# A change to a kernel

A Trainium2 kernel in Tile for eight cores. Each change is traced through the code before it is run; then its result is given, and at the end why.

## The inputs

From the reference program:

~~~python
D_MODEL = 1024
BATCH = 1
SEQ = 2048
DEPTH = 1
CHUNK = 64
LRU_WIDTH = 512
LRU_HEADS = 8
LRU_HEAD_DIM = LRU_WIDTH // LRU_HEADS
LRU_CONV_WIDTH = 4
LRU_C = 8.0
GMLP_WIDTH = 512
GMLP_GROUPS = 4
GMLP_GROUP_DIM = GMLP_WIDTH // GMLP_GROUPS
GMLP_BLOCK = 128
MIX_WIDTH = LRU_WIDTH + GMLP_WIDTH
IN_COLS = 2 * LRU_WIDTH + 2 * GMLP_WIDTH
D_FF = 3 * D_MODEL
FFN_CONV_WIDTH = 3
N_MOD = 6
EPS = 1e-6
kernel_name = "hybrid_rglru_gmlp_convffn_block"
_first_inputs = setup_float32
_narrow_inputs = setup_float32
~~~

The reference program's inputs, by name, type and shape, before any split over the cores:

~~~text
x: bfloat16 [1, 2048, 1024]
c: bfloat16 [1, 1024]
w_ada: bfloat16 [1, 1024, 6144]
b_ada: bfloat16 [1, 6144]
g_mix_pre: bfloat16 [1, 1024]
g_mix_post: bfloat16 [1, 1024]
w_in: bfloat16 [1, 1024, 2048]
conv_w: bfloat16 [1, 4, 512]
conv_b: bfloat16 [1, 512]
w_rgate: bfloat16 [1, 8, 64, 64]
b_rgate: bfloat16 [1, 8, 64]
w_igate: bfloat16 [1, 8, 64, 64]
b_igate: bfloat16 [1, 8, 64]
lru_a: bfloat16 [1, 512]
v_norm_g: bfloat16 [1, 512]
v_norm_b: bfloat16 [1, 512]
w_spatial: bfloat16 [1, 4, 128, 128]
b_spatial: bfloat16 [1, 4, 128]
g_lru_out: bfloat16 [1, 512]
g_gmlp_out: bfloat16 [1, 512]
w_out: bfloat16 [1, 1024, 1024]
g_ffn_pre: bfloat16 [1, 1024]
g_ffn_post: bfloat16 [1, 1024]
w_up: bfloat16 [1, 1024, 6144]
ffn_conv_w: bfloat16 [1, 3, 6144]
ffn_conv_b: bfloat16 [1, 6144]
w_down: bfloat16 [1, 3072, 1024]
~~~

## The kernel

This version passes the check below. Parts that the changes do not touch are left out, as marked.

~~~python
import contextlib
from concourse import bass, mybir
from concourse.libnrt import (
    TRN2_NUM_CORES_PER_NODE,
    PhysicalAddress,
    get_dma_mask_from_physical,
    logical_to_physical_core_id,
)
from concourse.masks import make_identity
AF = mybir.ActivationFunctionType
OP = mybir.AluOpType
F32 = mybir.dt.float32
BF = mybir.dt.bfloat16
AX = mybir.AxisListType
ET = mybir.EngineType
EPS = 1e-6
ALL8 = ("core_a", "core_b", "hbm")
EARLY = 8
def input_shard_spec():
    return {"c": (None, ALL8), "w_ada": (None, ALL8, None)}
def kernel(tc, ins, outs):
    nc = tc.nc
    ins = {k: v[:] for k, v in ins.items()}
    out = outs[0][:][0]
    x = ins["x"][0]
    groups = [list(range(8))]
    w_in, w_out, w_up, w_down = (ins[k][0] for k in ("w_in", "w_out", "w_up", "w_down"))
    w_ada = ins["w_ada"][0]
    sync_dep = mybir.DependencyInfo(mybir.DependencyClass.Sync, mybir.DependencyReason.DATA)
    with (
        tc.sbuf_pool(name="const", bufs=1) as cp,
        tc.sbuf_pool(name="ring", bufs=8) as wp,
        tc.sbuf_pool(name="work", bufs=2) as tp,
        tc.psum_pool(name="ps", bufs=8) as pp,
        contextlib.ExitStack() as stack,
        tc.manual_schedule(engines={ET.PE, ET.Activation, ET.DVE, ET.Pool, ET.SP}),
    ):
        mp = stack.enter_context(tc.sbuf_pool(name="mid", bufs=1))
        def ps(shape=(128, 512), dt=F32):
            return pp.tile(list(shape), dt, tag="ps", name="ps")
        def rows(ap):
            return ap.flatten().rearrange("(r p) -> r p", p=128)
        V, A, P, T = nc.vector, nc.scalar, nc.gpsimd, nc.tensor
        flight = []
        def stream(dst, src, after=None):
            d = nc.sync.dma_start(out=dst, in_=src)
            if len(flight) >= 3:
                tc.add_manual_dep(d.ins, flight[-3], sync_dep, reason="bounded queue")
            if after is not None:
                tc.add_manual_dep(d.ins, after, sync_dep, reason="after a send")
            flight.append(d.ins.name)
        def kmaj(w, c0, after=None, nm="wk"):
            t = wp.tile([128, 8, 512], BF, tag="w", name=nm)
            src = w[:, c0 : c0 + 512].rearrange("(k p) c -> p k c", p=128)
            stream(t[:, 0:4, :], src[:, 0:4, :])
            stream(t[:, 4:8, :], src[:, 4:8, :], after)
            return t
        def rmaj(w, r0, after=None, nm="wr"):
            t = wp.tile([128, 4, 1024], BF, tag="w", name=nm)
            src = w[r0 : r0 + 512, :].rearrange("(k p) c -> p k c", p=128)
            stream(t[:, 0:2, :], src[:, 0:2, :])
            stream(t[:, 2:4, :], src[:, 2:4, :], after)
            return t
        ones = cp.tile([128, 512], BF, name="ones")
        V.memset(ones[:], 1.0)
        la = cp.tile([128, 4], BF, name="la")
        A.dma_start(out=la[:], in_=ins["lru_a"][0].rearrange("(b p) -> p b", p=128))
        dum = cp.tile([128, 1], F32, name="dum")
        A.activation(dum[:], ones[:, 0:1], AF.Tanh)
        c_t = cp.tile([128, 1], BF, name="c_t")
        nc.sync.dma_start(out=c_t[:], in_=ins["c"].rearrange("a p -> p a"))
        ada01 = mp.tile([128, 2048], BF, tag="m4a", name="ada01")
        nc.sync.dma_start(out=ada01[:, 0:1024], in_=w_ada[:, 0:1024])
        xb = cp.tile([128, 2, 1024], BF, name="xb")
        xh = mp.tile([4, 1024], BF, name="xh")
        spid = nc.sync.partition_id()
        nc.sync.dma_start(out=xh[:], in_=x[bass.ds((spid * 256 + 2044) % 2048, 4), :])
        for t in (1, 0):
            nc.sync.dma_start(out=xb[:, t, :], in_=x[bass.ds(spid * 256 + t * 128, 128), :])
        nc.sync.dma_start(out=ada01[:, 1024:2048], in_=w_ada[:, 1024:2048])
        def rowset(names, eng, nm):
            n = sum(k for _, k in names)
            t = mp.tile([n, 128], BF, name=nm)
            off, pos = {}, 0
            for name, k in names:
                eng.dma_start(out=t[pos : pos + k, :], in_=rows(ins[name]))
                off[name] = pos
                pos += k
            return t, off
        pE, offE = rowset(
            [("b_ada", 48), ("g_mix_pre", 8), ("conv_w", 16), ("conv_b", 4), ("b_rgate", 4), ("b_igate", 4)], P, "pE"
        )
        parts, everys = [], []
        for i, n in enumerate((16, 8, 24)):
            parts.append(cp.tile([128, n], F32, name=f"part{i}"))
            everys.append(cp.tile([128, 8, n], F32, name=f"every{i}"))
        class Gather:
            def __init__(self, dst, name):
                self.dst = dst
                self.ctx = tc.collective(replica_groups=groups, shared_outs=[dst], sems=1, stream=name)
                self.cc = self.ctx.__enter__()
            def send(self, src):
                cc = self.cc
                (recv,) = cc.sems
                inc = cc.remote_dma_broadcast_einops(self.dst, src, remote_sem=recv, repeat="R p f -> S p R f")
                cc.wait_inc(recv, inc, acquire=[self.dst])
                self.ctx.__exit__(None, None, None)
        x_mod0 = Gather(everys[0][:], "mod0")
        ident = cp.tile([128, 128], BF, name="ident")
        make_identity(nc, ident[:])
        mhalf = cp.tile([128, 2], F32, name="mhalf")
        V.memset(mhalf[:], -0.5)
        mrow = cp.tile([128, 8], F32, name="mrow")
        V.memset(mrow[:], 1.0)
        V.memset(mrow[:, 0:1], 0.0)
        cA = cp.tile([128, 4, 9], F32, name="cA")
        cH = cp.tile([128, 4, 9], F32, name="cH")
        V.memset(cA[:], 0.0)
        V.memset(cH[:], 0.0)
        hall = cp.tile([128, 9, 16], BF, name="hall")
        V.memset(hall[:, 0, :], 0.0)
        wg = []
        for nm in ("w_rgate", "w_igate"):
            t = cp.tile([128, 4, 128], BF, name="bd_" + nm)
            V.memset(t[:], 0.0)
            wg.append(t)
        zeros = mp.tile([128, 256], F32, name="zeros")
        V.memset(zeros[:], 0.0)
        vpid = V.partition_id()
        mask = cp.tile([128, 1], F32, name="mask")
        V.tensor_copy(out=mask[:], in_=mrow[:, bass.ds(vpid, 1)])
        def tiny(nm, n=1, p=128, bufs=2):
            return tp.tile([p, n], F32, tag=nm, name=nm, bufs=bufs)
        def pw(dst, src):
            n = src.shape[-1]
            P.tensor_tensor(out=dst, in0=src, in1=mhalf[: src.shape[0], 0:n], op=OP.pow)
        def keep_busy(n):
            pw_ = ps()
            for _ in range(n):
                T.matmul(pw_[:], lhsT=ones[:, 0:128], rhs=ones[:], start=True, stop=True)
        keep_busy(10)
        cth = cp.tile([128, 1], F32, name="cth")
        A.activation(cth[:], c_t[:], AF.Tanh, scale=0.5)
        chalf = cp.tile([128, 1], F32, name="chalf")
        V.tensor_scalar(out=chalf[:], in0=c_t[:], scalar1=0.5, scalar2=None, op0=OP.mult)
        cact = cp.tile([128, 1], BF, name="cact")
        V.scalar_tensor_tensor(out=cact[:], in0=cth[:], scalar=1.0, in1=chalf[:], op0=OP.add, op1=OP.mult)
        def mod_mm(pm, src, b0, b1):
            for b in range(b0, b1):
                T.matmul(pm[:, b : b + 1], lhsT=src[:, b * 128 : (b + 1) * 128], rhs=cact[:], start=True, stop=True)
# ... lines 151 to 155 left out
        ab = cp.tile([128, 4], F32, name="ab")
        e = cp.tile([128, 4], F32, name="e")
        d = cp.tile([128, 4], F32, name="d")
        s = cp.tile([128, 4], F32, name="s")
        s2 = cp.tile([128, 4], F32, name="s2")
        acc = cp.tile([128, 4], F32, name="acc")
        relu = cp.tile([128, 4], F32, name="relu")
        sp = cp.tile([128, 4], F32, name="sp")
        sp2 = cp.tile([128, 4], F32, name="sp2")
        spm4 = cp.tile([128, 4], F32, name="spm4")
        def softplus():
# ... lines 167 to 181 left out
            )
            yield V.tensor_scalar(out=sp2[:], in0=sp[:], scalar1=2.0, scalar2=None, op0=OP.mult)
            yield V.tensor_scalar(out=spm4[:], in0=sp[:], scalar1=-4.0, scalar2=None, op0=OP.mult)
        soft = softplus()
        def step(n):
            for _ in range(n):
                next(soft, None)
        xn = mp.tile([128, 2, 1024], BF, tag="m4b", name="xn")
        scr = tp.tile([128, 1024], BF, tag="scq", name="scq")
        xhs = mp.tile([4, 1024], BF, name="xhs")
        sah, sch, rh = tiny("sah"), tiny("sch"), tiny("rh")
        A.activation(ab[:], la[:], AF.Abs)
        A.activation(e[:], ab[:], AF.Exp, scale=-1.0)
        step(8)
        A.activation(xhs[:], xh[:], AF.Square, accum_out=sah[0:4])
        V.tensor_scalar(out=sch[0:4], in0=sah[0:4], scalar1=1024 * EPS, scalar2=None, op0=OP.add)
        pw(rh[0:4], sch[0:4])
        rx = {}
        sums = {t: (tiny("sa"), tiny("sb"), tiny("sc"), tiny("r")) for t in (1, 0)}
        for t in (1, 0):
            sa, sb, sc, r = sums[t]
            A.activation(scr[:, 0:512], xb[:, t, 0:512], AF.Square, accum_out=sa[:])
            V.scalar_tensor_tensor(
                out=scr[:, 512:1024], in0=xb[:, t, 512:1024], scalar=1.0, in1=xb[:, t, 512:1024],
                op0=OP.mult, op1=OP.mult, accum_out=sb[:],
            )
            step(1)
            V.tensor_scalar(out=sc[:], in0=sb[:], scalar1=sa[:], scalar2=1024 * EPS, op0=OP.add, op1=OP.add)
            pw(r[:], sc[:])
            rx[t] = r
            if t == 1:
                V.tensor_scalar(
                    out=xhs[:], in0=xh[:], scalar1=rh[0:4], scalar2=32.0, op0=OP.mult, op1=OP.mult
                )
        p0_copy = A.copy(parts[0][:], pm0[:, 0:16]).ins.name
        x_mod0.send(parts[0][:])
        x_mod1 = Gather(everys[1][:], "mod1")
        V.tensor_scalar(out=xn[:, 1, :], in0=xb[:, 1, :], scalar1=rx[1][:], scalar2=32.0, op0=OP.mult, op1=OP.mult)
        V.tensor_scalar(out=xn[:, 0, :], in0=xb[:, 0, :], scalar1=rx[0][:], scalar2=32.0, op0=OP.mult, op1=OP.mult)
        cE = cp.tile([128, 84], F32, name="cE")
        ptE = ps((128, 84), BF)
        banks = [ps((128, 3, 260), BF) for _ in range(3)]
        def bank(k, lo, hi):
            return banks[k // 3][:, k % 3, lo:hi]
        def transp(t):
            for k in range(8):
                T.transpose(bank(k, 4 + t * 128, 132 + t * 128), xn[:, t, k * 128 : (k + 1) * 128], ident[:])
        for k in range(8):
            T.transpose(bank(k, 0, 4), xhs[:, k * 128 : (k + 1) * 128], ident[0:4, 0:4])
        transp(1)
        T.transpose(ptE[:], pE[:], ident[0:84, 0:84])
        sh1 = cp.tile([128, 16], F32, name="sh1")
        V.tensor_reduce(out=sh1[:], in_=everys[0][:].rearrange("p r f -> p f r"), axis=AX.X, op=OP.add)
        V.tensor_copy(out=cE[:], in_=ptE[:])
        def colE(name, i=0, n=1):
            return cE[:, offE[name] + i : offE[name] + i + n]
        keep_busy(1)
        transp(0)
        keep_busy(2)
        dconv = mp.tile([128, 4, 4, 128], BF, name="dconv")
        def diag(b, eng):
            for k in range(4):
                w = colE("conv_w", 4 * k + b)
                if eng is V:
                    V.tensor_scalar(out=dconv[:, b, k, :], in0=ident[:], scalar1=w, scalar2=None, op0=OP.mult)
                else:
                    A.activation(dconv[:, b, k, :], ident[:], AF.Copy, scale=w)
        S1 = cp.tile([128, 8], F32, name="S1")
        V.tensor_tensor(out=sh1[:], in0=sh1[:], in1=colE("b_ada", 0, 16), op=OP.add)
        V.scalar_tensor_tensor(
            out=S1[:], in0=sh1[:, 8:16], scalar=1.0, in1=colE("g_mix_pre", 0, 8), op0=OP.add, op1=OP.mult
        )
        hT = mp.tile([128, 8, 288], BF, name="hT")
        def modulate(eng, dst, src, k, S, sh):
            if eng is V:
                V.tensor_scalar(
                    out=dst, in0=src, scalar1=S[:, k : k + 1], scalar2=sh[:, k : k + 1], op0=OP.mult, op1=OP.add
                )
            else:
                A.activation(dst, src, AF.Identity, scale=S[:, k : k + 1], bias=sh[:, k : k + 1])
        KORD = (0, 3, 1, 2, 4, 5, 6, 7)
# ... lines 263 to 266 left out
        hb = cp.tile([128, 8], F32, name="hb")
        V.tensor_scalar(out=hb[:], in0=colE("b_rgate", 0, 8), scalar1=0.5, scalar2=None, op0=OP.mult)
# ... lines 269 to 271 left out
        win = {}
        t = wp.tile([128, 8, 512], BF, tag="w", name="win0")
# ... lines 274 to 277 left out
        win[0] = t
# ... lines 279 to 282 left out
        ada2 = mp.tile([128, 1024], BF, name="ada2")
        stream(ada2[:], w_ada[:, 2048:3072])
        win[3] = kmaj(w_in, 1536, None, "win3")
        win[2] = kmaj(w_in, 1024, None, "win2")
        win[1] = kmaj(w_in, 512, None, "win1")
        wout = {}
        wout[0] = rmaj(w_out, 0, None, "wout0")
        wsp = mp.tile([128, 4, 128], BF, name="wsp")
        P.dma_start(out=wsp[:], in_=ins["w_spatial"][0].rearrange("g i j -> i g j"))
        vnb = mp.tile([128, 512], BF, name="vnb")
        P.dma_start(out=vnb[:], in_=ins["v_norm_b"].broadcast_to([128, 512]))
        bsp = mp.tile([1, 512], BF, name="bsp")
        P.dma_start(out=bsp[:], in_=ins["b_spatial"].rearrange("a g i -> a (g i)"))
# ... lines 296 to 299 left out
        pb = mp.tile([96, 128], BF, name="pb")
        pc = mp.tile([96, 128], BF, name="pc")
        fcw = rows(ins["ffn_conv_w"])
        P.dma_start(out=pb[:], in_=fcw[0:96, :])
        P.dma_start(out=pc[0:48, :], in_=fcw[96:144, :])
        P.dma_start(out=pc[48:96, :], in_=rows(ins["ffn_conv_b"]))
        av = mp.tile([128, 4, 256], F32, name="av")
        qv = mp.tile([128, 4, 256], F32, name="qv")
        hl = mp.tile([128, 4, 256], F32, name="hl")
        Ac = mp.tile([128, 4, 256], F32, name="Ac")
        carry = cp.tile([128, 2, 4], F32, name="carry")
        pz, zbs, pxs, xcbs, pgs, tis = {}, {}, {}, {}, {}, {}
        def z_mm(b, lo=0, hi=8):
            if lo == 0:
                pz[b] = ps((128, 259))
            for k in KORD[lo:hi]:
                T.matmul(
                    pz[b][:], lhsT=win[0][:, k, b * 128 : (b + 1) * 128], rhs=hT[:, k, 29:288],
                    start=(k == 0), stop=(k == 7),
                )
        def z_out(b):
            zbs[b] = tp.tile([128, 259], BF, tag="zb", name="zb", bufs=3)
            V.tensor_copy(out=zbs[b][:], in_=pz[b][:])
            V.tensor_scalar(out=zbs[b][:, 0:3], in0=zbs[b][:, 0:3], scalar1=mask[:], scalar2=None, op0=OP.mult)
        def conv_mm(b):
            pxs[b] = ps((128, 256))
            for k in range(4):
                T.matmul(
                    pxs[b][:], lhsT=dconv[:, b, k, :], rhs=zbs[b][:, k : k + 256], start=(k == 0), stop=(k == 3)
                )
        def conv_out(b):
            xcbs[b] = tp.tile([128, 256], BF, tag="xcb", name="xcb", bufs=4)
            V.tensor_scalar(out=xcbs[b][:], in0=pxs[b][:], scalar1=colE("conv_b", b), scalar2=None, op0=OP.add)
        def gates_mm(b):
            pgs[b] = ps((128, 2, 256))
            for i in range(2):
                T.matmul(pgs[b][:, i, :], lhsT=wg[i][:, b, :], rhs=xcbs[b][:], start=True, stop=True)
        def gate_act(b):
            tr = pgs[b][:, 0, :]
            A.activation(hl[:, b, :], pgs[b][:, 1, :], AF.Tanh, scale=0.5, bias=hb[:, 4 + b : 5 + b])
            A.activation(tr, tr, AF.Tanh, scale=0.5, bias=hb[:, b : b + 1])
            A.activation(av[:, b, :], tr, AF.Exp, scale=spm4[:, b : b + 1], bias=spm4[:, b : b + 1])
            A.activation(qv[:, b, :], tr, AF.Tanh, scale=sp2[:, b : b + 1], bias=sp2[:, b : b + 1])
        def gate_in(b):
            V.scalar_tensor_tensor(
                out=hl[:, b, :], in0=hl[:, b, :], scalar=1.0, in1=xcbs[b][:], op0=OP.add, op1=OP.mult
            )
        def gate_vec(b):
            V.scalar_tensor_tensor(
                out=hl[:, b, :], in0=av[:, b, :], scalar=1.0, in1=hl[:, b, :], op0=OP.add, op1=OP.mult
            )
        def decay_scan(b):
            V.tensor_tensor_scan(
                out=Ac[:, b, :], data0=av[:, b, :], data1=zeros[:], initial=1.0, op0=OP.mult, op1=OP.add
            )
        uT = mp.tile([128, 2, 4, 128], BF, name="uT")
        gT = mp.tile([128, 2, 4, 128], BF, name="gT")
        vn = mp.tile([128, 2, 512], BF, name="vn")
        pv, pu, pg = {}, {}, {}
        def v_mm(t, k0=0, k1=8):
            if k0 == 0:
                pv[t] = ps()
            for k in range(k0, k1):
                T.matmul(
                    pv[t][:], lhsT=hT[:, k, 32 + t * 128 : 160 + t * 128], rhs=win[3][:, k, :],
                    start=(k == 0), stop=(k == 7),
                )
        def c_mm(dst, t, w):
            dst[t] = ps((128, 4, 128))
            for b in range(4):
                for k in range(8):
                    T.matmul(
                        dst[t][:, b, :], lhsT=w[:, k, b * 128 : (b + 1) * 128],
                        rhs=hT[:, k, 32 + t * 128 : 160 + t * 128], start=(k == 0), stop=(k == 7),
                    )
        def colL(name, i=0, n=1):
            return cL[:, offL[name] + i : offL[name] + i + n]
        wsT = mp.tile([128, 4, 128], BF, name="wsT")
        Tb = mp.tile([128, 4, 128], F32, name="Tb")
        cL = cp.tile([128, 36], F32, name="cL")
        fcol = cp.tile([128, 192], F32, name="fcol")
        call = cp.tile([128, 8, 8], F32, name="call")
        z_mm(0)
        z_mm(1)
        z_out(0)
        z_mm(2, 0, 4)
        conv_mm(0)
        z_out(1)
        conv_out(0)
        z_mm(2, 4, 8)
        gates_mm(0)
        conv_mm(1)
        gate_act(0)
        diag(3, V)
        conv_out(1)
        z_mm(3, 0, 4)
        gates_mm(1)
        z_out(2)
# ... lines 398 to 420 left out
        V.tensor_copy(out=parts[1][:], in_=pm1[:, 0:8])
# ... lines 422 to 428 left out
        V.tensor_copy(out=wsT[:], in_=ptW[:])
# ... lines 430 to 433 left out
        V.tensor_copy(out=cL[:], in_=ptL[:])
# ... lines 435 to 437 left out
        for b in range(0, 4, 2):
            A.activation(qv[:, b : b + 2, :], qv[:, b : b + 2, :], AF.Sqrt, scale=0.25)
        A.copy(fcol[:], pt[:])
        V.tensor_copy(out=carry[:, 0, :], in_=Ac[:, :, 255])
        pT = ps((128, 4, 128))
        for g in range(4):
            T.matmul(pT[:, g, :], lhsT=vnb[:, g * 128 : (g + 1) * 128], rhs=wsT[:, g, :], start=True, stop=False)
            T.matmul(pT[:, g, :], lhsT=ones[0:1, 0:128], rhs=bsp[:, g * 128 : (g + 1) * 128], start=False, stop=True)
        c_mm(pu, 1, win[2])
        v_mm(0)
        def bx(b):
            V.tensor_tensor(out=hl[:, b, :], in0=hl[:, b, :], in1=qv[:, b, :], op=OP.mult)
        def state_scan(b):
            V.tensor_tensor_scan(
                out=hl[:, b, :], data0=av[:, b, :], data1=hl[:, b, :], initial=0.0, op0=OP.mult, op1=OP.add
            )
        bx(0)
        bx(1)
        state_scan(0)
        bx(2)
        state_scan(1)
        bx(3)
        state_scan(2)
        state_scan(3)
        h_copy = V.tensor_copy(out=carry[:, 1, :], in_=hl[:, :, 255]).ins.name
        c_mm(pg, 1, win[1])
        c_mm(pu, 0, win[2])
        c_mm(pg, 0, win[1])
        gcs = {}
        def mod_cols(i, b0, n, name):
            m = cp.tile([128, n], F32, name=name)
            V.tensor_reduce(out=m[:], in_=everys[i][:].rearrange("p r f -> p f r"), axis=AX.X, op=OP.add)
            V.tensor_tensor(out=m[:], in0=m[:], in1=colE("b_ada", b0, n), op=OP.add)
            return m
        def gate_cols(nm, m):
            gcs[nm] = cp.tile([128, 8], BF, name="gc" + nm)
            V.scalar_tensor_tensor(
                out=gcs[nm][:], in0=m, scalar=32.0, in1=colL(nm, 0, 8), op0=OP.mult, op1=OP.mult
            )
        def gate_rows(nm, G):
            for half in range(2):
                pG = ps()
                for k in range(4):
                    kk = half * 4 + k
                    T.matmul(
                        pG[:, k * 128 : (k + 1) * 128], lhsT=gcs[nm][:, kk : kk + 1].broadcast_to([128, 128]),
                        rhs=ident[:], start=True, stop=True,
                    )
                A.copy(G[:, half * 512 : (half + 1) * 512], pG[:])
        gv, mv, rvs = {}, {}, {}
        def v_stats(t):
            gv[t] = tp.tile([128, 512], F32, tag="gv", name="gv")
            A.activation(gv[t][:], pv[t][:], AF.Gelu_apprx_tanh)
            st = tp.tile([128, 6], F32, tag="st", name="st")
            V.bn_stats(out=st[:], in_=gv[t][:])
            mv[t] = tp.tile([128, 2], F32, tag="mv", name="mv")
            V.bn_aggr(out=mv[t][:], in_=st[:])
            ve = tiny("ve")
            V.tensor_scalar(out=ve[:], in0=mv[t][:, 1:2], scalar1=EPS, scalar2=None, op0=OP.add)
            rvs[t] = tiny("rv")
            pw(rvs[t][:], ve[:])
        def v_norm(t):
            V.tensor_scalar(
                out=vn[:, t, :], in0=gv[t][:], scalar1=mv[t][:, 0:1], scalar2=rvs[t][:], op0=OP.subtract, op1=OP.mult
            )
        yb = mp.tile([128, 8, 2, 128], BF, tag="m4b", name="yb")
        ysq = mp.tile([128, 8, 2, 128], BF, tag="m4a", name="ysq")
        hin = cp.tile([128, 4], F32, name="hin")
        sms = {}
        def gmlp_mm(t):
            sms[t] = ps((128, 4, 128))
            for g in range(4):
                T.matmul(
                    sms[t][:, g, :], lhsT=vn[:, t, g * 128 : (g + 1) * 128], rhs=wsT[:, g, :], start=True, stop=True
                )
        def gmlp(t):
            sm = tp.tile([128, 4, 128], BF, tag="h", name="sm")
            for g in range(4):
                V.scalar_tensor_tensor(
                    out=sm[:, g, :], in0=sms[t][:, g, :], scalar=colL("v_norm_g", g), in1=Tb[:, g, :],
                    op0=OP.mult, op1=OP.add,
                )
            V.tensor_tensor(out=yb[:, 4:8, t, :], in0=sm[:], in1=uT[:, t], op=OP.mult)
            A.activation(ysq[:, 4:8, t, :], yb[:, 4:8, t, :], AF.Square)
        def lru_out(t):
            h = tp.tile([128, 4, 128], BF, tag="h", name="h")
            for b in range(4):
                V.scalar_tensor_tensor(
                    out=h[:, b, :], in0=Ac[:, b, t * 128 : t * 128 + 128], scalar=hin[:, b : b + 1],
                    in1=hl[:, b, t * 128 : t * 128 + 128], op0=OP.mult, op1=OP.add,
                )
            V.tensor_tensor(out=yb[:, 0:4, t, :], in0=h[:], in1=gT[:, t], op=OP.mult)
            A.activation(ysq[:, 0:4, t, :], yb[:, 0:4, t, :], AF.Square)
        x_carry.send(carry[:].rearrange("p a b -> p (a b)"))
        x_mod2 = Gather(everys[2][:], "mod2")
        wout[1] = rmaj(w_out, 512, h_copy, "wout1")
        ada35 = wp.tile([128, 3072], BF, tag="w", name="ada35")
        stream(ada35[:], w_ada[:, 3072:6144])
        wup = {}
        for j in range(6):
            for q in range(2):
                wup[j, q] = kmaj(w_up, q * 3072 + j * 512, None, "wup")
        wdn = [rmaj(w_down, j * 512, None, "wdn") for j in range(6)]
        def row_scale(eng, part, b):
            g = colL(("g_lru_out", "g_gmlp_out")[part], b)
            if eng is V:
                V.tensor_scalar(out=wout[part][:, b, :], in0=wout[part][:, b, :], scalar1=g, scalar2=None, op0=OP.mult)
            else:
                A.activation(wout[part][:, b, :], wout[part][:, b, :], AF.Copy, scale=g)
        v_stats(1)
        A.activation(gT[:, 1], pg[1][:], AF.Gelu_apprx_tanh)
        A.activation(uT[:, 1], pu[1][:], AF.Gelu_apprx_tanh)
        row_scale(A, 0, 0)
        row_scale(A, 0, 1)
        A.copy(Tb[:], pT[:])
        v_norm(1)
        cS = cp.tile([128, 4, 9], F32, name="cS")
        V.tensor_copy(out=cA[:, :, 1:9], in_=call[:, :, 0:4].rearrange("p r b -> p b r"))
        V.tensor_copy(out=cH[:, :, 1:9], in_=call[:, :, 4:8].rearrange("p r b -> p b r"))
        def fl(t):
            return t[:].rearrange("p b r -> p (b r)")
        V.tensor_tensor_scan(out=fl(cS), data0=fl(cA), data1=fl(cH), initial=0.0, op0=OP.mult, op1=OP.add)
        V.tensor_copy(out=hin[:].unsqueeze(2), in_=cS[:, :, bass.ds(vpid, 1)])
        gmlp_mm(1)
        row_scale(A, 0, 2)
        lru_out(1)
        row_scale(V, 0, 3)
        gmlp(1)
        v_stats(0)
        A.activation(uT[:, 0], pu[0][:], AF.Gelu_apprx_tanh)
        A.activation(gT[:, 0], pg[0][:], AF.Gelu_apprx_tanh)
        for b in range(4):
            row_scale(V, 1, b)
        md1 = mod_cols(1, 16, 8, "md1")
        gate_cols("g_mix_post", md1[:])
        x2 = cp.tile([128, 2, 1024], F32, name="x2")
        xn2 = cp.tile([128, 2, 1024], BF, name="xn2")
        h2T = cp.tile([128, 8, 288], BF, name="h2T")
        wo = {}
        def wo_mm(t, part):
            if t not in wo:
                wo[t] = (ps((128, 2)), {})
            pss, banks_ = wo[t]
            for half in range(2):
                p_ = ps()
                for b in range(4):
                    T.matmul(
                        p_[:], lhsT=yb[:, part * 4 + b, t, :],
                        rhs=wout[part][:, b, half * 512 : half * 512 + 512], start=(b == 0), stop=(b == 3),
                    )
                banks_[part, half] = p_
                if half == 0:
                    for b in range(4):
                        T.matmul(
                            pss[:, part : part + 1], lhsT=ysq[:, part * 4 + b, t, :], rhs=ones[:, 0:1],
                            start=(b == 0), stop=(b == 3),
                        )
        H = (slice(0, 512), slice(512, 1024))
        def wo_norm(t, G, p0, p1):
            pss, banks_ = wo[t]
            yo = tp.tile([128, 1024], BF, tag="yob", name="yo")
            yq = tp.tile([128, 1024], BF, tag="yq", name="yq")
            ss = tiny("ss", 2)
            rys = {}
            def ry_of(part):
                ssy, rys[part] = tiny(f"ssy{part}"), tiny(f"ry{part}")
                V.tensor_scalar(
                    out=ssy[:], in0=pss[:, part : part + 1], scalar1=1.0 / 512, scalar2=EPS, op0=OP.mult, op1=OP.add
                )
                pw(rys[part][:], ssy[:])
            ry_of(p0)
            for half in range(2):
                A.activation(yo[:, H[half]], banks_[p0, half][:], AF.Copy, scale=rys[p0][:])
            yield
            ry_of(p1)
            yield
            for half in range(2):
                V.scalar_tensor_tensor(
                    out=yo[:, H[half]], in0=banks_[p1, half][:], scalar=rys[p1][:], in1=yo[:, H[half]],
                    op0=OP.mult, op1=OP.add,
                )
            yield
            for half in range(2):
                sc_ = tp.tile([128, 512], BF, tag="sc_", name="sc_")
                A.activation(sc_[:], yo[:, H[half]], AF.Square, accum_out=ss[:, half : half + 1])
            yield
            for half in range(2):
                V.tensor_tensor(out=yq[:, H[half]], in0=yo[:, H[half]], in1=G[:, H[half]], op=OP.mult)
            s1, ro = tiny("s1"), tiny("ro")
            V.tensor_scalar(
                out=s1[:], in0=ss[:, 0:1], scalar1=ss[:, 1:2], scalar2=1024 * EPS, op0=OP.add, op1=OP.add
            )
            pw(ro[:], s1[:])
            yield
            ss3 = tiny("ss3", 2)
            scq = tp.tile([128, 1024], BF, tag="scq", name="scq")
            for half in range(2):
                V.scalar_tensor_tensor(
                    out=x2[:, t, H[half]], in0=yq[:, H[half]], scalar=ro[:], in1=xb[:, t, H[half]],
                    op0=OP.mult, op1=OP.add,
                )
            yield
            for half in range(2):
                A.activation(scq[:, H[half]], x2[:, t, H[half]], AF.Square, accum_out=ss3[:, half : half + 1])
            yield
            s3, r2, r32 = tiny("s3"), tiny("r2"), tiny("r32")
            V.tensor_scalar(
                out=s3[:], in0=ss3[:, 0:1], scalar1=ss3[:, 1:2], scalar2=1024 * EPS, op0=OP.add, op1=OP.add
            )
            pw(r2[:], s3[:])
            yield
            V.tensor_scalar(out=r32[:], in0=r2[:], scalar1=32.0, scalar2=None, op0=OP.mult)
            V.tensor_scalar(
                out=xn2[:, t, 0:512], in0=x2[:, t, 0:512], scalar1=r2[:], scalar2=32.0, op0=OP.mult, op1=OP.mult
            )
            A.activation(xn2[:, t, 512:1024], x2[:, t, 512:1024], AF.Copy, scale=r32[:])
            yield
        def h2(t):
            for half in range(2):
                bank_ = ps((128, 4, 128), BF)
                for k in range(4):
                    kk = half * 4 + k
                    T.transpose(bank_[:, k, :], xn2[:, t, kk * 128 : (kk + 1) * 128], ident[:])
                for k in range(4):
                    kk = half * 4 + k
                    modulate((V, A)[half], h2T[:, kk, 32 + t * 128 : 160 + t * 128], bank_[:, k, :], kk, S2, sh2)
        wo_mm(1, 0)
        n1 = wo_norm(1, G1_ := cp.tile([128, 1024], BF, name="G1"), 0, 1)
        next(n1)
        gate_rows("g_mix_post", G1_)
        lru_out(0)
        wo_mm(1, 1)
        next(n1)
        v_norm(0)
        next(n1)
        next(n1)
        gmlp_mm(0)
        next(n1)
        pm2 = ps((128, 24))
        mod_mm(pm2, ada35, 0, 24)
        V.tensor_copy(out=parts[2][:], in_=pm2[:, 0:24])
        x_mod2.send(parts[2][:])
        x_halo = Gather(hall[:, 1:9, :], "halo")
        next(n1)
        next(n1)
        gmlp(0)
        wo_mm(0, 0)
        n0 = wo_norm(0, G1_, 0, 1)
        wo_mm(0, 1)
        md = mod_cols(2, 24, 24, "md")
        S2 = cp.tile([128, 8], F32, name="S2")
        V.scalar_tensor_tensor(
            out=S2[:], in0=md[:, 8:16], scalar=1.0, in1=colL("g_ffn_pre", 0, 8), op0=OP.add, op1=OP.mult
        )
        sh2 = md[:, 0:8]
        next(n1)
        next(n1)
        h2(1)
        hs_ = cp.tile([128, 8, 2], BF, name="hs_")
        V.tensor_copy(out=hs_[:], in_=h2T[:, :, 286:288])
        x_halo.send(hs_[:].rearrange("p a b -> p (a b)"))
        gate_cols("g_ffn_post", md[:, 16:24])
        act = cp.tile([128, 24, 256], BF, name="act")
        ub = cp.tile([128, EARLY, 2, 258], BF, name="ub")
        def up_mm(f, q, c0, n):
            pf = ps((128, n))
            for k in (0, 4, 1, 5, 2, 6, 3, 7):
                T.matmul(
                    pf[:], lhsT=wup[f // 4, q][:, k, (f % 4) * 128 : (f % 4 + 1) * 128],
                    rhs=h2T[:, k, 30 + c0 : 30 + c0 + n], start=(k == 0), stop=(k == 7),
                )
            return pf
        def up_keep(f, c0, n):
            for q in range(2):
                pf = up_mm(f, q, c0, n)
                A.copy(ub[:, f, q, c0 : c0 + n], pf[:])
        def taps(f, srcs):
            halves = []
            for q in range(2):
                fb = q * 24 + f
                u = srcs[q]
                cv = tp.tile([128, 256], F32, tag=f"cv{q}", name="cv")
                A.activation(
                    cv[:], u[:, 2:258], AF.Identity, scale=fcol[:, 96 + fb : 97 + fb],
                    bias=fcol[:, 144 + fb : 145 + fb],
                )
                V.scalar_tensor_tensor(
                    out=cv[:], in0=u[:, 1:257], scalar=fcol[:, 48 + fb : 49 + fb], in1=cv[:], op0=OP.mult, op1=OP.add
                )
                co = tp.tile([128, 256], BF, tag=f"co{q}", name="co")
                V.scalar_tensor_tensor(
                    out=co[:], in0=u[:, 0:256], scalar=fcol[:, fb : fb + 1], in1=cv[:], op0=OP.mult, op1=OP.add
                )
                halves.append(co)
            def finish():
                ge = tp.tile([128, 256], BF, tag="ge", name="ge")
                A.activation(ge[:], halves[0][:], AF.Gelu_apprx_tanh)
                P.tensor_tensor(out=act[:, f, :], in0=ge[:], in1=halves[1][:], op=OP.mult)
            return finish
        for f in range(EARLY):
            up_keep(f, 130, 128)
            next(n0, None)
        for _ in n0:
            pass
        h2(0)
        V.tensor_copy(
            out=h2T[:, :, 30:32],
            in_=hall[:, bass.ds(vpid, 1), :].rearrange("p r (k c) -> p (r k) c", k=8),
        )
        for f in range(EARLY):
            up_keep(f, 0, 130)
        stack.close()
        lp = stack.enter_context(tc.sbuf_pool(name="late", bufs=1, reuse_waits="tile"))
        gats = [
            [lp.tile([128, n_, 1024], BF, name=f"gat{t}_{k}") for k, n_ in enumerate((1,) * 7)]
            for t in range(2)
        ]
        fo = lp.tile([128, 2, 1024], BF, name="fo")
        G2 = lp.tile([128, 1024], BF, name="G2")
        yof = [lp.tile([128, 1024], F32, name=f"yof{t}") for t in range(2)]
        gate_rows("g_ffn_post", G2)
        pend = None
        kept = list(range(EARLY))
        for i, f in enumerate(range(EARLY, 24)):
            todo = [taps(f, [up_mm(f, q, 0, 258) for q in range(2)])]
            if kept and i % 2 == 0:
                g = kept.pop(0)
                todo.append(taps(g, [ub[:, g, q, :] for q in range(2)]))
            for p_ in pend or ():
                p_()
            pend = todo
        for p_ in pend:
            p_()
        assert not kept
        chunks = [(0, 512), (512, 256), (768, 256)]
        FORD = list(range(EARLY, 24)) + list(range(EARLY))
        def down(t):
            pd = []
            for c0, n in chunks:
                p_ = ps((128, n))
                for f in FORD:
                    T.matmul(
                        p_[:], lhsT=act[:, f, t * 128 : t * 128 + 128], rhs=wdn[f // 4][:, f % 4, c0 : c0 + n],
                        start=(f == FORD[0]), stop=(f == FORD[-1]),
                    )
                pd.append(p_)
            return pd
        def final(t, pd):
            yo = yof[t]
            ss = tiny("ssf", 3)
            for i, (c0, n) in enumerate(chunks):
                sc_ = tp.tile([128, 512], BF, tag="sc_", name="sc_")
# ... lines 790 to 804 left out
        def open_gather(t):
            ctx = tc.collective(
                replica_groups=groups, shared_outs=[g_[:] for g_ in gats[t]], sems=7, stream=f"gather{t}"
            )
            return ctx, ctx.__enter__()
        def gather(t, ctx, cc):
            ov = out.rearrange("(r t p) d -> t p r d", r=8, p=128)[t]
            for arm in tc.SwitchCoreId([ET.Pool, ET.SP], n=512):
                rank = arm.logical % 8
                if rank == 0:
                    nc.sync.dma_start(out=ov[:, 0, :], in_=fo[:, t, :])
                    cc.wait_entry_barrier(synchronizes=[g_[:] for g_ in gats[t]])
                    for i in (0, 1, 3, 4, 5, 2, 6):
                        cc.wait_inc(cc.sems[i], 8, acquire=[gats[t][i][:]])
# ... lines 819 to 839 left out
~~~

## The check

Each version is built for the chip and then run in the instruction-level simulator with its race detector on. The run must end, and the outputs must be finite and agree with the reference within bounds. A version can fail by a data race, a semaphore race, a deadlock, NaN or inf, wrong values, a read of memory that it has not written, or a refusal by the build. The simulator fills memory that was never written with NaN and refuses most reads of bytes that still belong to an earlier tile. Tile gives a tile its slot at its first write; tiles of one tag take their slots in the order in which the code first writes them, while other ready work may be reordered; a deadlock over slots is found when the kernel is built. The race detector takes semaphore waits and drains, with what follows from them, as order. Queue order serves between TensorE's matmuls and transposes, except in the row-tile case below; on another engine it does not order a compute instruction's write after an earlier compute instruction's read, whatever the distance. It also counts as data races, when nothing orders them, two engines on one PSUM bank and 32-partition quadrant, reads included; two matmuls from different row tiles of one tiling mode into one bank and quadrant; and two Pool instructions in which different Q7 cores both read or both write the same 16 partitions, the cores being counted from each operand's start partition. A wait on an engine's compute instruction covers its earlier compute instructions. Most reads of SBUF or PSUM bytes last written under another tensor's name are refused, padding included.

## Change 1, to the kernel above

~~~diff
--- before.py
+++ after.py
@@ -15,7 +15,7 @@
 ET = mybir.EngineType
 EPS = 1e-6
 ALL8 = ("core_a", "core_b", "hbm")
-EARLY = 8
+EARLY = 6
 def input_shard_spec():
     return {"c": (None, ALL8), "w_ada": (None, ALL8, None)}
 def kernel(tc, ins, outs):
@@ -63,21 +63,21 @@
             return t
         ones = cp.tile([128, 512], BF, name="ones")
         V.memset(ones[:], 1.0)
-        la = cp.tile([128, 4], BF, name="la")
-        A.dma_start(out=la[:], in_=ins["lru_a"][0].rearrange("(b p) -> p b", p=128))
-        dum = cp.tile([128, 1], F32, name="dum")
-        A.activation(dum[:], ones[:, 0:1], AF.Tanh)
+        xb = cp.tile([128, 2, 1024], BF, name="xb")
+        xh = mp.tile([4, 1024], BF, name="xh")
+        apid = A.partition_id()
+        for t in (1, 0):
+            A.dma_start(out=xb[:, t, :], in_=x[bass.ds(apid * 256 + t * 128, 128), :])
+        A.dma_start(out=xh[:], in_=x[bass.ds((apid * 256 + 2044) % 2048, 4), :])
         c_t = cp.tile([128, 1], BF, name="c_t")
         nc.sync.dma_start(out=c_t[:], in_=ins["c"].rearrange("a p -> p a"))
         ada01 = mp.tile([128, 2048], BF, tag="m4a", name="ada01")
         nc.sync.dma_start(out=ada01[:, 0:1024], in_=w_ada[:, 0:1024])
-        xb = cp.tile([128, 2, 1024], BF, name="xb")
-        xh = mp.tile([4, 1024], BF, name="xh")
-        spid = nc.sync.partition_id()
-        nc.sync.dma_start(out=xh[:], in_=x[bass.ds((spid * 256 + 2044) % 2048, 4), :])
-        for t in (1, 0):
-            nc.sync.dma_start(out=xb[:, t, :], in_=x[bass.ds(spid * 256 + t * 128, 128), :])
+        la = cp.tile([128, 4], BF, name="la")
+        nc.sync.dma_start(out=la[:], in_=ins["lru_a"][0].rearrange("(b p) -> p b", p=128))
         nc.sync.dma_start(out=ada01[:, 1024:2048], in_=w_ada[:, 1024:2048])
+        dum = cp.tile([128, 1], F32, name="dum")
+        A.activation(dum[:], ones[:, 0:1], AF.Tanh)
         def rowset(names, eng, nm):
             n = sum(k for _, k in names)
             t = mp.tile([n, 128], BF, name=nm)
@@ -193,12 +193,9 @@
         A.activation(ab[:], la[:], AF.Abs)
         A.activation(e[:], ab[:], AF.Exp, scale=-1.0)
         step(8)
-        A.activation(xhs[:], xh[:], AF.Square, accum_out=sah[0:4])
-        V.tensor_scalar(out=sch[0:4], in0=sah[0:4], scalar1=1024 * EPS, scalar2=None, op0=OP.add)
-        pw(rh[0:4], sch[0:4])
+        sums = {t: (tiny("sa"), tiny("sb"), tiny("sc"), tiny("r")) for t in (1, 0)}
         rx = {}
-        sums = {t: (tiny("sa"), tiny("sb"), tiny("sc"), tiny("r")) for t in (1, 0)}
-        for t in (1, 0):
+        def stats(t):
             sa, sb, sc, r = sums[t]
             A.activation(scr[:, 0:512], xb[:, t, 0:512], AF.Square, accum_out=sa[:])
             V.scalar_tensor_tensor(
@@ -209,15 +206,17 @@
             V.tensor_scalar(out=sc[:], in0=sb[:], scalar1=sa[:], scalar2=1024 * EPS, op0=OP.add, op1=OP.add)
             pw(r[:], sc[:])
             rx[t] = r
-            if t == 1:
-                V.tensor_scalar(
-                    out=xhs[:], in0=xh[:], scalar1=rh[0:4], scalar2=32.0, op0=OP.mult, op1=OP.mult
-                )
+        stats(1)
+        stats(0)
+        A.activation(xhs[:], xh[:], AF.Square, accum_out=sah[0:4])
+        V.tensor_scalar(out=xn[:, 1, :], in0=xb[:, 1, :], scalar1=rx[1][:], scalar2=32.0, op0=OP.mult, op1=OP.mult)
         p0_copy = A.copy(parts[0][:], pm0[:, 0:16]).ins.name
+        V.tensor_scalar(out=xn[:, 0, :], in0=xb[:, 0, :], scalar1=rx[0][:], scalar2=32.0, op0=OP.mult, op1=OP.mult)
+        V.tensor_scalar(out=sch[0:4], in0=sah[0:4], scalar1=1024 * EPS, scalar2=None, op0=OP.add)
+        pw(rh[0:4], sch[0:4])
+        V.tensor_scalar(out=xhs[:], in0=xh[:], scalar1=rh[0:4], scalar2=32.0, op0=OP.mult, op1=OP.mult)
         x_mod0.send(parts[0][:])
         x_mod1 = Gather(everys[1][:], "mod1")
-        V.tensor_scalar(out=xn[:, 1, :], in0=xb[:, 1, :], scalar1=rx[1][:], scalar2=32.0, op0=OP.mult, op1=OP.mult)
-        V.tensor_scalar(out=xn[:, 0, :], in0=xb[:, 0, :], scalar1=rx[0][:], scalar2=32.0, op0=OP.mult, op1=OP.mult)
         cE = cp.tile([128, 84], F32, name="cE")
         ptE = ps((128, 84), BF)
         banks = [ps((128, 3, 260), BF) for _ in range(3)]
@@ -226,17 +225,16 @@
         def transp(t):
             for k in range(8):
                 T.transpose(bank(k, 4 + t * 128, 132 + t * 128), xn[:, t, k * 128 : (k + 1) * 128], ident[:])
+        T.transpose(ptE[:], pE[:], ident[0:84, 0:84])
+        A.copy(cE[:], ptE[:])
+        transp(1)
+        sh1 = cp.tile([128, 16], F32, name="sh1")
+        V.tensor_reduce(out=sh1[:], in_=everys[0][:].rearrange("p r f -> p f r"), axis=AX.X, op=OP.add)
+        def colE(name, i=0, n=1):
+            return cE[:, offE[name] + i : offE[name] + i + n]
+        transp(0)
         for k in range(8):
             T.transpose(bank(k, 0, 4), xhs[:, k * 128 : (k + 1) * 128], ident[0:4, 0:4])
-        transp(1)
-        T.transpose(ptE[:], pE[:], ident[0:84, 0:84])
-        sh1 = cp.tile([128, 16], F32, name="sh1")
-        V.tensor_reduce(out=sh1[:], in_=everys[0][:].rearrange("p r f -> p f r"), axis=AX.X, op=OP.add)
-        V.tensor_copy(out=cE[:], in_=ptE[:])
-        def colE(name, i=0, n=1):
-            return cE[:, offE[name] + i : offE[name] + i + n]
-        keep_busy(1)
-        transp(0)
         keep_busy(2)
         dconv = mp.tile([128, 4, 4, 128], BF, name="dconv")
         def diag(b, eng):
@@ -319,8 +317,8 @@
                 )
         def z_out(b):
             zbs[b] = tp.tile([128, 259], BF, tag="zb", name="zb", bufs=3)
-            V.tensor_copy(out=zbs[b][:], in_=pz[b][:])
-            V.tensor_scalar(out=zbs[b][:, 0:3], in0=zbs[b][:, 0:3], scalar1=mask[:], scalar2=None, op0=OP.mult)
+            V.tensor_copy(out=zbs[b][:, 3:259], in_=pz[b][:, 3:259])
+            V.tensor_scalar(out=zbs[b][:, 0:3], in0=pz[b][:, 0:3], scalar1=mask[:], scalar2=None, op0=OP.mult)
         def conv_mm(b):
             pxs[b] = ps((128, 256))
             for k in range(4):
@@ -336,14 +334,19 @@
                 T.matmul(pgs[b][:, i, :], lhsT=wg[i][:, b, :], rhs=xcbs[b][:], start=True, stop=True)
         def gate_act(b):
             tr = pgs[b][:, 0, :]
+            A.activation(tr, tr, AF.Tanh, scale=0.5, bias=hb[:, b : b + 1])
             A.activation(hl[:, b, :], pgs[b][:, 1, :], AF.Tanh, scale=0.5, bias=hb[:, 4 + b : 5 + b])
-            A.activation(tr, tr, AF.Tanh, scale=0.5, bias=hb[:, b : b + 1])
             A.activation(av[:, b, :], tr, AF.Exp, scale=spm4[:, b : b + 1], bias=spm4[:, b : b + 1])
             A.activation(qv[:, b, :], tr, AF.Tanh, scale=sp2[:, b : b + 1], bias=sp2[:, b : b + 1])
         def gate_in(b):
-            V.scalar_tensor_tensor(
-                out=hl[:, b, :], in0=hl[:, b, :], scalar=1.0, in1=xcbs[b][:], op0=OP.add, op1=OP.mult
-            )
+            if b < 3:
+                g_ = tp.tile([128, 256], F32, tag="cvp", name="g_")
+                P.tensor_tensor(out=g_[:], in0=hl[:, b, :], in1=xcbs[b][:], op=OP.mult)
+                P.tensor_tensor(out=hl[:, b, :], in0=g_[:], in1=xcbs[b][:], op=OP.add)
+            else:
+                V.scalar_tensor_tensor(
+                    out=hl[:, b, :], in0=hl[:, b, :], scalar=1.0, in1=xcbs[b][:], op0=OP.add, op1=OP.mult
+                )
         def gate_vec(b):
             V.scalar_tensor_tensor(
                 out=hl[:, b, :], in0=av[:, b, :], scalar=1.0, in1=hl[:, b, :], op0=OP.add, op1=OP.mult
@@ -379,8 +382,10 @@
         cL = cp.tile([128, 36], F32, name="cL")
         fcol = cp.tile([128, 192], F32, name="fcol")
         call = cp.tile([128, 8, 8], F32, name="call")
-        z_mm(0)
-        z_mm(1)
+        z_mm(0, 0, 4)
+        z_mm(1, 0, 4)
+        z_mm(0, 4, 8)
+        z_mm(1, 4, 8)
         z_out(0)
         z_mm(2, 0, 4)
         conv_mm(0)
@@ -444,25 +449,24 @@
             T.matmul(pT[:, g, :], lhsT=vnb[:, g * 128 : (g + 1) * 128], rhs=wsT[:, g, :], start=True, stop=False)
             T.matmul(pT[:, g, :], lhsT=ones[0:1, 0:128], rhs=bsp[:, g * 128 : (g + 1) * 128], start=False, stop=True)
         c_mm(pu, 1, win[2])
-        v_mm(0)
         def bx(b):
-            V.tensor_tensor(out=hl[:, b, :], in0=hl[:, b, :], in1=qv[:, b, :], op=OP.mult)
+            (P if b > 1 else V).tensor_tensor(out=hl[:, b, :], in0=hl[:, b, :], in1=qv[:, b, :], op=OP.mult)
         def state_scan(b):
             V.tensor_tensor_scan(
                 out=hl[:, b, :], data0=av[:, b, :], data1=hl[:, b, :], initial=0.0, op0=OP.mult, op1=OP.add
             )
         bx(0)
+        state_scan(0)
         bx(1)
-        state_scan(0)
+        state_scan(1)
         bx(2)
-        state_scan(1)
+        state_scan(2)
         bx(3)
-        state_scan(2)
         state_scan(3)
         h_copy = V.tensor_copy(out=carry[:, 1, :], in_=hl[:, :, 255]).ins.name
         c_mm(pg, 1, win[1])
+        v_mm(0)
         c_mm(pu, 0, win[2])
-        c_mm(pg, 0, win[1])
         gcs = {}
         def mod_cols(i, b0, n, name):
             m = cp.tile([128, n], F32, name=name)
@@ -517,8 +521,10 @@
                     out=sm[:, g, :], in0=sms[t][:, g, :], scalar=colL("v_norm_g", g), in1=Tb[:, g, :],
                     op0=OP.mult, op1=OP.add,
                 )
+            yield
             V.tensor_tensor(out=yb[:, 4:8, t, :], in0=sm[:], in1=uT[:, t], op=OP.mult)
             A.activation(ysq[:, 4:8, t, :], yb[:, 4:8, t, :], AF.Square)
+            yield
         def lru_out(t):
             h = tp.tile([128, 4, 128], BF, tag="h", name="h")
             for b in range(4):
@@ -526,11 +532,16 @@
                     out=h[:, b, :], in0=Ac[:, b, t * 128 : t * 128 + 128], scalar=hin[:, b : b + 1],
                     in1=hl[:, b, t * 128 : t * 128 + 128], op0=OP.mult, op1=OP.add,
                 )
+            yield
             V.tensor_tensor(out=yb[:, 0:4, t, :], in0=h[:], in1=gT[:, t], op=OP.mult)
             A.activation(ysq[:, 0:4, t, :], yb[:, 0:4, t, :], AF.Square)
+            yield
         x_carry.send(carry[:].rearrange("p a b -> p (a b)"))
         x_mod2 = Gather(everys[2][:], "mod2")
-        wout[1] = rmaj(w_out, 512, h_copy, "wout1")
+        wout[1] = wp.tile([128, 4, 1024], BF, tag="w", name="wout1")
+        src1 = w_out[512:1024, :].rearrange("(k p) c -> p k c", p=128)
+        stream(wout[1][:, 0:2, :], src1[:, 0:2, :], h_copy)
+        stream(wout[1][:, 2:4, :], src1[:, 2:4, :])
         ada35 = wp.tile([128, 3072], BF, tag="w", name="ada35")
         stream(ada35[:], w_ada[:, 3072:6144])
         wup = {}
@@ -545,12 +556,14 @@
             else:
                 A.activation(wout[part][:, b, :], wout[part][:, b, :], AF.Copy, scale=g)
         v_stats(1)
+        row_scale(A, 0, 0)
         A.activation(gT[:, 1], pg[1][:], AF.Gelu_apprx_tanh)
         A.activation(uT[:, 1], pu[1][:], AF.Gelu_apprx_tanh)
-        row_scale(A, 0, 0)
+        A.copy(Tb[:], pT[:])
         row_scale(A, 0, 1)
-        A.copy(Tb[:], pT[:])
-        v_norm(1)
+        row_scale(A, 0, 2)
+        md1 = mod_cols(1, 16, 8, "md1")
+        gate_cols("g_mix_post", md1[:])
         cS = cp.tile([128, 4, 9], F32, name="cS")
         V.tensor_copy(out=cA[:, :, 1:9], in_=call[:, :, 0:4].rearrange("p r b -> p b r"))
         V.tensor_copy(out=cH[:, :, 1:9], in_=call[:, :, 4:8].rearrange("p r b -> p b r"))
@@ -558,18 +571,17 @@
             return t[:].rearrange("p b r -> p (b r)")
         V.tensor_tensor_scan(out=fl(cS), data0=fl(cA), data1=fl(cH), initial=0.0, op0=OP.mult, op1=OP.add)
         V.tensor_copy(out=hin[:].unsqueeze(2), in_=cS[:, :, bass.ds(vpid, 1)])
+        G1 = cp.tile([128, 1024], BF, name="G1")
+        gate_rows("g_mix_post", G1)
+        list(lru_out(1))
+        v_norm(1)
         gmlp_mm(1)
-        row_scale(A, 0, 2)
-        lru_out(1)
         row_scale(V, 0, 3)
-        gmlp(1)
+        list(gmlp(1))
         v_stats(0)
         A.activation(uT[:, 0], pu[0][:], AF.Gelu_apprx_tanh)
-        A.activation(gT[:, 0], pg[0][:], AF.Gelu_apprx_tanh)
         for b in range(4):
             row_scale(V, 1, b)
-        md1 = mod_cols(1, 16, 8, "md1")
-        gate_cols("g_mix_post", md1[:])
         x2 = cp.tile([128, 2, 1024], F32, name="x2")
         xn2 = cp.tile([128, 2, 1024], BF, name="xn2")
         h2T = cp.tile([128, 8, 288], BF, name="h2T")
@@ -662,27 +674,32 @@
                     kk = half * 4 + k
                     modulate((V, A)[half], h2T[:, kk, 32 + t * 128 : 160 + t * 128], bank_[:, k, :], kk, S2, sh2)
         wo_mm(1, 0)
-        n1 = wo_norm(1, G1_ := cp.tile([128, 1024], BF, name="G1"), 0, 1)
+        n1 = wo_norm(1, G1, 0, 1)
         next(n1)
-        gate_rows("g_mix_post", G1_)
-        lru_out(0)
+        c_mm(pg, 0, win[1])
         wo_mm(1, 1)
+        lru0 = lru_out(0)
+        A.activation(gT[:, 0], pg[0][:], AF.Gelu_apprx_tanh)
+        next(lru0)
         next(n1)
         v_norm(0)
         next(n1)
         next(n1)
+        next(lru0, None)
         gmlp_mm(0)
         next(n1)
+        gmlp0 = gmlp(0)
+        wo_mm(0, 0)
+        next(n1)
+        next(gmlp0)
+        next(n1)
+        next(gmlp0, None)
         pm2 = ps((128, 24))
         mod_mm(pm2, ada35, 0, 24)
         V.tensor_copy(out=parts[2][:], in_=pm2[:, 0:24])
         x_mod2.send(parts[2][:])
         x_halo = Gather(hall[:, 1:9, :], "halo")
-        next(n1)
-        next(n1)
-        gmlp(0)
-        wo_mm(0, 0)
-        n0 = wo_norm(0, G1_, 0, 1)
+        n0 = wo_norm(0, G1, 0, 1)
         wo_mm(0, 1)
         md = mod_cols(2, 24, 24, "md")
         S2 = cp.tile([128, 8], F32, name="S2")
@@ -711,7 +728,7 @@
             for q in range(2):
                 pf = up_mm(f, q, c0, n)
                 A.copy(ub[:, f, q, c0 : c0 + n], pf[:])
-        def taps(f, srcs):
+        def taps(f, srcs, second=V):
             halves = []
             for q in range(2):
                 fb = q * 24 + f
@@ -721,13 +738,20 @@
                     cv[:], u[:, 2:258], AF.Identity, scale=fcol[:, 96 + fb : 97 + fb],
                     bias=fcol[:, 144 + fb : 145 + fb],
                 )
-                V.scalar_tensor_tensor(
-                    out=cv[:], in0=u[:, 1:257], scalar=fcol[:, 48 + fb : 49 + fb], in1=cv[:], op0=OP.mult, op1=OP.add
-                )
                 co = tp.tile([128, 256], BF, tag=f"co{q}", name="co")
-                V.scalar_tensor_tensor(
-                    out=co[:], in0=u[:, 0:256], scalar=fcol[:, fb : fb + 1], in1=cv[:], op0=OP.mult, op1=OP.add
-                )
+                def tap(eng, dst, j):
+                    w = fcol[:, j * 48 + fb : j * 48 + fb + 1]
+                    if eng is V:
+                        V.scalar_tensor_tensor(
+                            out=dst[:], in0=u[:, j : j + 256], scalar=w, in1=cv[:], op0=OP.mult, op1=OP.add
+                        )
+                    else:
+                        pr = tp.tile([128, 256], F32, tag="cvp", name="pr")
+                        P.tensor_tensor(out=pr[:], in0=u[:, j : j + 256], in1=w.broadcast_to([128, 256]), op=OP.mult)
+                        P.tensor_tensor(out=dst[:], in0=pr[:], in1=cv[:], op=OP.add)
+                eng = (V, second)[q]
+                tap(eng, cv, 1)
+                tap(eng, co, 0)
                 halves.append(co)
             def finish():
                 ge = tp.tile([128, 256], BF, tag="ge", name="ge")
@@ -760,9 +784,9 @@
         kept = list(range(EARLY))
         for i, f in enumerate(range(EARLY, 24)):
             todo = [taps(f, [up_mm(f, q, 0, 258) for q in range(2)])]
-            if kept and i % 2 == 0:
+            if kept and i % 3 == 1:
                 g = kept.pop(0)
-                todo.append(taps(g, [ub[:, g, q, :] for q in range(2)]))
+                todo.append(taps(g, [ub[:, g, q, :] for q in range(2)], P))
             for p_ in pend or ():
                 p_()
             pend = todo
~~~

### Trace

1. The hunks, in diff order:
   - `EARLY` goes 8 to 6 (shape of `ub`, loop ranges, `FORD`).
   - The `xb`/`xh` loads move to the Activation queue and `la` to SP; `dum` comes later.
   - The row statistics become `stats(t)`; `xn` is written earlier, `xhs` later.
   - The `ptE` transpose goes first and `cE` is copied by `A`; the halo transposes go last; one `keep_busy` is gone.
   - `z_out` masks straight from PSUM.
   - `gate_act` swaps its tanh calls; `gate_in` goes to Pool for b<3 through the new tag `cvp`.
   - `z_mm(0)` and `z_mm(1)` interleave.
   - `bx` for b>1 goes to Pool; `v_mm(0)` and `c_mm(pg, 0, ...)` move later.
   - `gmlp` and `lru_out` become generators.
   - The `wout1` dependency moves to its first half.
   - `md1`, `G1` and `gate_rows` move earlier.
   - The `n1` interleaving changes.
   - `taps` gains `second`, using Pool and `cvp`; kept columns run at `i % 3 == 1`.

2. `EARLY`: do all kept columns get consumed? `range(6, 24)` gives i = 0..17, and `i % 3 == 1` hits 1, 4, 7, 10, 13, 16. That is six pops for six columns, so `assert not kept` holds. `FORD` is 6..23 then 0..5, all 24 columns. `ub` shrinks by 2·2·258·2 = 2064 bytes per partition, while `cvp` adds 2·1024 = 2048. Before padding, the net is 16 bytes less, and no other pool tile grows.

3. Loads: `apid` is read on the queue that uses it, with the same index expression as before. `la` is written by an SP DMA under its own name before `A.activation(ab[:], la[:], AF.Abs)`. `dum` reads `ones`, already memset. Closed by tracked dependencies.

4. Statistics: `sums` is allocated before `stats` runs, and each of its tags holds two tiles in two bufs. `rx[1]` and `rx[0]` are set before the `xn` lines. The chain `sah` → `sch` → `rh` → `xhs` is complete before the halo transposes read `xhs`.

5. Transposes: `bank(k, 0, 4)` starts at (k%3)·520 bytes and `bank(k, 4, ...)` eight bytes on. Both are 4-byte aligned with even runs, which the Trainium skill's PSUM page asks of 2-byte transposes. Columns 0:4, 4:132 and 132:260 are all still filled. `A.copy(cE[:], ptE[:])` reads bf16 from PSUM on ScalarE, which may read any dtype there.

6. `z_out`: columns 3:259 are copied and 0:3 masked from `pz`, so the conv reads `k : k + 256` see only written bytes. In `z_mm`, k=0 opens and k=7 closes each group. Tiles `pz[0]` and `pz[1]` are separate banks, so neither start clears the other's bits.

7. `gate_in` on Pool: g = hl·xcb, then hl = g + xcb, equal to (hl+1)·xcb. All operands are SBUF from partition 0. `bx` on Pool likewise touches only `hl` and `qv`. Neither violates the no-PSUM rule for Pool.

8. Generators: does `n1` reach its end before `h2(1)`? `wo_norm` has nine yields. The calls now number 1, 1, 1, 1, 1, 1, 1, then two after `S2`: nine, so `xn2[:, 1]` is written. `lru0` is advanced twice before `wo_mm(0, 0)`, so `yb[:, 0:4, 0]` and its squares exist. `gmlp0` is advanced twice before `wo_mm(0, 1)`, and `gmlp_mm(0)` follows `v_norm(0)`.

9. PSUM slots, eight: at `gate_rows`, the live tiles can be `pv[1]`, `pT`, `pu[1]`, `pg[1]`, `pv[0]`, `pu[0]`, plus two `pG`, which makes eight. `A` empties `pv[1]`, `pg[1]`, `pu[1]` and `pT` ahead of the `pG` copies, and none of those reads waits on `pG`. Later `pss` and four banks of `wo[0]` leave three slots for `bank_` and `pf`, which drain. In the weight ring, `win[1]` is held until `c_mm(pg, 0, win[1])`; the wup load that takes its slot feeds only later up-matmuls.

10. `taps` with `second=P`: operand legality first. The P call is made only with `ub` sources, which are SBUF. `w.broadcast_to([128, 256])` is SBUF, and `pr` and `cv` are fp32. The sums equal the V form. Nothing wrong in the arithmetic.

11. `taps`, slots: tag `co1` comes from `tp` with `bufs=2`. How many are live around a kept column? Run the loop.
   - i=0: f=6. `co1` #1 is written by V. `pend` is empty, then becomes [finish 6].
   - i=1: f=7. `co1` #2 is written by V. Now `g = 0`: `taps(0, ..., P)` writes `co1` #3 by `P.tensor_tensor(out=dst[:], in0=pr[:], in1=cv[:], op=OP.add)`. Only after this does `for p_ in pend or (): p_()` emit finish 6.
   
   Tile #3 needs a slot, and #1 is the oldest holder. Its last reader is finish 6: `P.tensor_tensor(out=act[:, f, :], in0=ge[:], in1=halves[1][:], op=OP.mult)`. Tile #2 is freed only by finish 7, emitted at i=2.

12. Which engine orders these? Both the write of `co1` #3 and finish 6 are on Pool, and `tc.manual_schedule(engines={..., ET.Pool, ...})` names Pool, so its code order is taken as its queue order. The Trainium skill's PSUM page states that the GpSimd queue is strict FIFO. The write of #3 stands ahead of finish 6 on Pool and waits for the slot that finish 6 releases. That is a cycle within one queue.

13. Did the earlier form have the same cycle? There, three `co1` were also wanted across two trips, but V wrote the third and Pool ran the finish. The `cv` activations precede the gelu on `A`, and V's wait on Pool was met because Pool waited only for earlier work. So the crossing was harmless. Now V's third `co0` also waits for finish 6 behind the blocked Pool write, so V stalls too.

14. `cvp` itself: each `pr` is read by the very next Pool instruction and then freed. It adds no second cycle.

15. `final`, `gather` and `softplus` are partly left out; nothing in the finding rests on them. The arithmetic, operands, PSUM banks and space all close. The slot cycle on `co1` at i=1 arises whatever the timing, provided Pool keeps code order, and the build looks for slot deadlocks, so it would be met before any run. The forecast is a deadlock found at build.

Verdict before the run: it deadlocks (chance of passing: 7 in 100).

### Result

The version deadlocked.

~~~text
concourse.bass_interp.DeadlockException: Deadlock detected!
Tile co_1435 (needed by I-1441, InstTensorTensor from kernel.py::751) is waiting for a slot of tag 'co1' of pool 'work' (bufs=2); all of that tag's slots are held by co_1397, co_1425.
Tile ge_1476 (needed by I-1477, InstActivation from kernel.py::758) is waiting for a slot of tag 'ge' (without tag= or offset=, a tile's tag is its name) of pool 'work' (bufs=2); all of that tag's slots are held by ge_1442, ge_1473.
Tile ps_1598 (needed by I-1599, InstMatmult from kernel.py::722) is waiting for a slot of tag 'ps' (without tag= or offset=, a tile's tag is its name) of pool 'ps' (bufs=8); all of that tag's slots are held by ps_1454, ps_1479, ps_1488, ps_1510, ps_1519, ps_1555, ps_1564, ps_1589.
Tile wdn_737 (needed by I-738, InstDMACopy from kernel.py::46) is waiting for a slot of tag 'w' of pool 'ring' (bufs=8); all of that tag's slots are held by wdn_731, wdn_734, wup_713, wup_716, wup_719, wup_722, wup_725, wup_728.
If the tiles on a line above must be live at the same time, raise bufs= for their tag or give some of them another tag.
Core 0, ins I-739, InstDMACopy from kernel.py::46 deadlocked waiting for instruction I-738, InstDMACopy from kernel.py::46 to start in instruction I-739
Core 0, ins I-741, InstDMACopy from kernel.py::46 deadlocked waiting for instruction I-738, InstDMACopy from kernel.py::46 to start in instruction I-741
Core 0, ins I-745, InstDMACopy from kernel.py::46 deadlocked waiting for instruction I-744, InstDMACopy from kernels/tile_own_2788a1ee55d
~~~

## Trying a fix

Step 11 found this fault, and step 12 its Pool-queue cycle: `co_1435`, needed by I-1441 at line 751, is its third `co1`; `co_1397` and `co_1425` are the first two. The finish must precede the kept column's Pool taps; reordering costs no space, unlike raising `bufs`.

~~~diff
--- before.py
+++ after.py
@@ -785,9 +785,9 @@
         for i, f in enumerate(range(EARLY, 24)):
             todo = [taps(f, [up_mm(f, q, 0, 258) for q in range(2)])]
+            for p_ in pend or ():
+                p_()
             if kept and i % 3 == 1:
                 g = kept.pop(0)
                 todo.append(taps(g, [ub[:, g, q, :] for q in range(2)], P))
-            for p_ in pend or ():
-                p_()
             pend = todo
         for p_ in pend:
~~~

At i=1 finish 6 now stands ahead of the third `co1` write on Pool. At i=2 the fourth, on V, waits for finish 7, which needs only earlier taps and a gelu behind ready `cv` activations; at i=3 the fifth waits for finish 0, emitted at i=2. The pattern repeats every three trips. Space is unchanged. The remaining risk is a separate fault, such as a race on the moved Pool work, hidden by the deadlock. Chance of passing: 83 in 100.

The patched version passed the check.

The run confirms that emitting the pending finishes first cures the deadlock, and it shows no race behind it; the patched version was not run on a chip. All the change's Pool work stays. Given up is an overlap: a kept column's Pool taps now stand behind the pending finishes and the gelus they read. The printed lines show no second place with this cycle.

## Why change 1 failed

The deciding rule has two parts. That tiles of a tag take slots at first write in code order is stated under the check; that listed engines keep code order is read from `tc.manual_schedule`, and both the message and the passing reorder fit it.

In the kernel before the change V wrote the third `co1`, so Pool could reach `finish`.

On a chip. The build stops while the instructions are being ordered, so no program exists and nothing reaches a chip.

The trace in hindsight. The forecast was right, and steps 11 and 12 decided it. The patched version bears them out: it changes only where the finishes stand in code order.

Step 13 is false in "behind the blocked Pool write, so V stalls too". V's third `co0` waits only for the gelu of column 6's `finish`, the last read of `halves[0]`, which is an Activation instruction and does not stand behind the Pool write. The message has no `co0` line; V is stopped later, at column 8's `co1`, which comes after the third one in the same tag.

To carry over. When a write into a rotating tag moves to another engine, check in code order whether the read that frees the slot it needs is emitted later on that same engine, or waits for something that is, especially where a deferred `finish` keeps tiles alive across loop trips.
